# A change to a kernel

A Trainium2 kernel in raw Bass. Each change is traced through the code before it is run; then its result is given, and at the end why.

## The inputs

From the reference program:

~~~python
D_MODEL = 1024
BATCH = 1
SEQ = 512
DEPTH = 1
DEC_BATCH = 8
DEC_SEQ = 8
PAST_LEN = 4096
PAGE_SIZE = 128
M_HEADS = 4
M_DK = D_MODEL // 8
M_DV = D_MODEL // M_HEADS
G_HEADS = 4
G_DK = D_MODEL // 8
G_DV = D_MODEL // G_HEADS
G_RANK = 16
G_TAU = 16.0
D_FF = 2688
CONV_W = 3
PLE_DIM = 256
CHUNK = 64
EPS = 1e-6
MQK_W = M_HEADS * M_DK
MV_W = M_HEADS * M_DV
GK_W = G_HEADS * G_DK
GV_W = G_HEADS * G_DV
IN_SIZES = [MQK_W, MQK_W, MV_W, M_HEADS, M_HEADS, MV_W,
            GK_W, GK_W, GV_W, G_RANK, GV_W,
            D_MODEL, D_MODEL]
N_IN = sum(IN_SIZES)
SPLIT_IDX = [int(v) for v in np.cumsum(IN_SIZES)[:-1]]
kernel_name = "mlstm_gla_gated_hybrid_step"
_drawn_inputs = setup_inputs
def setup_inputs(seed: int = 0) -> dict:
    key = jax.random.key(seed)
    ks = iter(jax.random.split(key, 40))
    def nrm(shape, scale):
        return jax.random.normal(next(ks), shape, jnp.float32) * scale
    def gain(shape):
        return 1.0 + nrm(shape, 0.05)
    d = {}
    d['x_prompt'] = nrm((BATCH, SEQ, D_MODEL), 1.0)
    d['x_sample'] = nrm((DEC_BATCH, DEC_SEQ, D_MODEL), 1.0)
    d['state_mlstm_C'] = nrm((DEPTH, DEC_BATCH, M_HEADS, M_DK, M_DV), 0.05)
    d['state_mlstm_n'] = nrm((DEPTH, DEC_BATCH, M_HEADS, M_DK), 0.5)
    d['state_mlstm_m'] = nrm((DEPTH, DEC_BATCH, M_HEADS), 1.0)
    d['state_gla_S'] = nrm((DEPTH, DEC_BATCH, G_HEADS, G_DK, G_DV), 0.1)
    d['state_ffn_conv'] = nrm((DEPTH, DEC_BATCH, CONV_W - 1, D_FF), 1.0)
    d['p_prompt'] = nrm((DEPTH, BATCH, SEQ, PLE_DIM), 1.0)
    d['p_sample'] = nrm((DEPTH, DEC_BATCH, DEC_SEQ, PLE_DIM), 1.0)
    d['norm_mix_g'] = gain((DEPTH, D_MODEL))
    d['w_in'] = nrm((DEPTH, D_MODEL, N_IN), D_MODEL ** -0.5)
    d['b_mi'] = nrm((DEPTH, M_HEADS), 0.1)
    d['b_mf'] = jnp.linspace(3.0, 6.0, M_HEADS, dtype=jnp.float32)[None, :] + nrm((DEPTH, M_HEADS), 0.1)
    d['g_mnorm'] = gain((DEPTH, MV_W))
    d['w_lr2'] = nrm((DEPTH, G_RANK, GK_W), G_RANK ** -0.5)
    d['b_lr2'] = nrm((DEPTH, GK_W), 0.1)
    d['g_gnorm'] = gain((DEPTH, GV_W))
    d['w_pa'] = nrm((DEPTH, MV_W, D_MODEL), MV_W ** -0.5)
    d['w_pb'] = nrm((DEPTH, GV_W, D_MODEL), GV_W ** -0.5)
    d['w_o'] = nrm((DEPTH, D_MODEL, D_MODEL), 0.5 * D_MODEL ** -0.5)
    d['norm_ffn_g'] = gain((DEPTH, D_MODEL))
    d['w_up'] = nrm((DEPTH, D_MODEL, 2 * D_FF), D_MODEL ** -0.5)
    d['conv_w'] = nrm((DEPTH, CONV_W, D_FF), CONV_W ** -0.5)
    d['conv_b'] = nrm((DEPTH, D_FF), 0.02)
    d['w_down'] = nrm((DEPTH, D_FF, D_MODEL), 0.5 * D_FF ** -0.5)
    d['norm_ple_g'] = gain((DEPTH, D_MODEL))
    d['w_ple_gate'] = nrm((DEPTH, D_MODEL, D_MODEL), D_MODEL ** -0.5)
    d['w_ple_proj'] = nrm((DEPTH, PLE_DIM, D_MODEL), 0.5 * PLE_DIM ** -0.5)
    d['final_norm_g'] = gain((D_MODEL,))
    return d
def setup_inputs(seed=0):
    import zlib
    import numpy as np
    out = dict(_drawn_inputs(seed))
    spreads = {}
    factors = {'g_mnorm': 7.476, 'g_gnorm': 6.989, 'conv_b': 8.0, 'norm_ple_g': 133.857}
    for name, (base, spread) in spreads.items():
        noise = np.random.default_rng([zlib.crc32(name.encode()), seed]).standard_normal(out[name].shape)
        drawn = base * np.exp(spread * noise) if base else spread * noise
        out[name] = __import__('jax').numpy.asarray(drawn.astype(out[name].dtype))
    for name, factor in factors.items():
        out[name] = (out[name] * factor).astype(out[name].dtype)
    return out
~~~

## The kernel

This version passes the check below. Parts that the changes do not touch are left out, as marked.

~~~python
from contextlib import ExitStack
import numpy as np
import concourse.bass as bass
from concourse import mybir
F32 = mybir.dt.float32
F32R = mybir.dt.float32r
I8 = mybir.dt.int8
ALU = mybir.AluOpType
ACT = mybir.ActivationFunctionType
P = 128
D = 1024
KT = D // P
TP, NB, LS = 512, 8, 8
TS = NB * LS
T = TP + TS
HALF = T // 2
EARLY = 6
H = 4
DK, DV = 128, 256
L = 128
NC = TP // L
FF = 2688
FT = FF // P
PLE = 256
PK = PLE // P
RANK = 16
TAU = 16.0
EPS = 1e-6
NY_POOL = 3
NGT = 4
WARM_PRODUCTS = 15
IDLE_PRODUCTS = 7
V_BY_VECTOR = {"mv": (1, 3), "gv": (0, 1, 3)}
UW = 2048
NORM_MIX, NORM_M, NORM_G, NORM_FFN, NORM_PLE, NORM_OUT = range(6)
PROMPT_LEVELS = [64, 32, 16, 8, 4, 2, 1]
SAMPLE_LEVELS = [4, 2, 1]
ZMO, ZGG, ZGA, ZGB = 0, 8, 16, 24
def chunk_span(c):
    return (c * L, L) if c < NC else (TP, TS)
# ... lines 41 to 47 left out
    at = {x: n for n, x in enumerate(units)}
    sched = [("norm_in",)]
    def lo(u):
        if u >= 1 and u + 1 < len(units) and units[u + 1] != ("pgate", 4):
            sched.append(("lo", u + 1))
    def unit(kind, i, after=None, before=()):
# ... lines 54 to 70 left out
    def units_of(kind, n, after):
        for i in range(n):
            unit(kind, i, {0: after.get(2 * i, ()), 1: after.get(2 * i + 1, ())})
# ... lines 74 to 86 left out
    def lpre(c, g):
        return [("lsub", c, g), ("lmul", c, g)]
    def gpre(c):
        return [("gpre", c), ("lsub", c, 0), ("gmul", c), ("lmul", c, 0)]
# ... lines 91 to 134 left out
MID = {("mq", 1, 0): {4: ("rspread", 0)},
       ("up", 0, 0): {KT - 1: ("rsum", 1)}, ("up", 0, 1): {4: ("rspread", 1)},
       ("pgate", 0, 0): {KT: ("rspread", 2)}}
SPANS = [(2 * L, T), (0, 2 * L)]
X_PIECES = [(0, 1), (1, 2), (2, 4), (4, 6), (6, 8)]
SECOND_HALF = {1: 1, 3: 2, 5: 3, 13: 5}
PLE_ORDER = [(0, n) for n in range(KT)] + [(1, (n + 4) % KT) for n in range(KT)]
def chunks_of(n):
    return {3: (2, 3, 4), 4: (0, 1)}.get(n, tuple(range(NC + 1)))
def levels_of(c, g):
    return (PROMPT_LEVELS if c < NC else SAMPLE_LEVELS)[2 * g:2 * g + 2]
def tiles_of(kind, i):
    if kind in ("mv", "gv"):
        return [(kind, (i, c)) for c in range(NC + 1)]
    if kind == "up":
        return [("gate", i), ("val", i)]
    if kind == "down":
        return [("down", i // 2)] if i % 2 else []
    if kind == "pproj":
        return [("pproj", n) for n in range(KT)]
    if kind == "pgate":
        return [("pgate", g) for g in {0: (0, 1), 1: (2, 3), 2: (4, 5, 8, 9), 3: (6, 7, 10, 11),
                                       4: (12, 13), 5: (14, 15)}[i]]
    return [(kind, 2 * i), (kind, 2 * i + 1)]
# ... lines 159 to 174 left out
def build(nc, ins, outs):
# ... lines 176 to 194 left out
    zs = nc.dram_tensor("gate_scratch", [32, P, T], F32).ap()
    hs = nc.dram_tensor("residual_scratch", [KT, P, T], F32).ap()
    with ExitStack() as ctx:
        base = 16512
        where = [base]
        def at(name, shape, dt, offset):
            return nc.alloc_sbuf_tensor_at(name, shape, dt, offset=offset)
        def put(name, shape, dt=F32):
            n = int(np.prod(shape[1:])) * (1 if dt == I8 else 4)
            t = at(name, shape, dt, where[0])
            where[0] += (n + 31) // 32 * 32
            return t
# ... lines 207 to 209 left out
        NMASK = where[0]
# ... lines 211 to 223 left out
        CONVST = where[0]
        convst = put("convst", [P, FT, NB, 2])
        stat = put("stat", [P, 3, NC + 1])
        wraw = put("wraw", [P, 2, UW])
        whi = put("whi", [P, 2, UW], F32R)
        wlo = put("wlo", [P, 2, UW], F32R)
        X = where[0]
        fm = [P, KT, T]
        ahi = at("ahi", fm, F32R, X)
        alo = at("alo", fm, F32R, X + 18432)
        VM = X + 36864
        vm = at("vm", [P, NC + 1, H, DV + 1], F32, VM)
        xT = at("xT", fm, F32, VM)
        VG = VM + 20576
        vg = at("vg", [P, NC + 1, H, DV], F32, VG)
        cst = at("cst", [P, 2, H, DV + 1], F32, VG)
# ... lines 240 to 245 left out
        QM = VG + 20480
# ... lines 247 to 249 left out
        stg = at("stg", [P, 2, T], F32, QM + 9216)
# ... lines 251 to 258 left out
        QG = QM + 18432
# ... lines 260 to 266 left out
        ST = QG + 18432
# ... lines 268 to 278 left out
        QB = G0 + 8192
# ... lines 280 to 285 left out
        MK = QB + 6400 + 1056
# ... lines 287 to 291 left out
        SM = MK + 6912
# ... lines 293 to 306 left out
        gt = at("gt", [P, NGT, T], F32, QG + 9216)
        sgt = at("sgt", [P, T], F32, MK)
        bt_t = at("bt_t", [P, 1, T], F32, MK + 2304)
        merged = at("merged", fm, F32, VM)
        mghi = at("mghi", fm, F32R, VG)
        mglo = at("mglo", fm, F32R, QM)
        xr = at("xr", [P, 2, T], F32, VM)
        hst = at("hst", [P, 2, T], F32, VM + 4608)
        achi = at("achi", [P, FT, T], F32R, X + 36864)
        aclo = at("aclo", [P, FT, T], F32R, X + 36864 + FT * T * 4)
        FS = X + 36864 + 2 * FT * T * 4
        GW = 2 + TP + NB * (2 + LS)
        gbuf = at("gbuf", [P, GW], F32, FS)
        cv = at("cv", [P, GW], F32, FS + 2400)
        sg = at("sg", [P, GW], F32, FS + 4800)
        vrs = at("vrs", [P, T], F32, FS + 7200)
        af = at("af", [P, T], F32, FS + 9504)
        acc = at("acc", [P, T], F32, FS + 11808)
        sq2 = at("sq2", [P, T], F32, FS + 14112)
        rsv = at("rsv", [P, T], F32, FS + 16416)
        convout = at("convout", [P, FT, 2 + 2 * NB], F32, FS + 18720)
        sqp = [sq2, af]
        h2 = at("h2", fm, F32, X)
        h3 = at("h3", fm, F32, X + 18432)
        ehi = at("ehi", fm, F32R, X + 36864)
        elo = at("elo", fm, F32R, X + 36864 + 18432)
        pj = at("pj", fm, F32, X + 36864 * 2)
        praw = at("praw", [P, PK, T], F32, X + 18432)
# ... lines 335 to 338 left out
        ps = ctx.enter_context(nc.psum_tensor("ps", [P, 2, 2, 512], F32))
        aux = ctx.enter_context(nc.psum_tensor("aux", [P, 4, 512], F32))
        def sem(name):
            return ctx.enter_context(nc.semaphore(name))
        def sems(name, n):
            return [sem(f"{name}{i}") for i in range(n)]
# ... lines 345 to 353 left out
        split_hi = sem("split_hi")
        split_lo = sem("split_lo")
        half_done = sem("half_done")
        tile_ready = sem("tile_ready")
        tile_free = sems("tile_free", 2)
# ... lines 359 to 434 left out
        xr_in = sems("xr_in", 2)
        h_pre = sem("h_pre")
        c_hi = sem("c_hi")
        c_lo = sem("c_lo")
        hs_out = sems("hs_out", 2)
        ff_g = sem("ff_g")
        ff_cv = sem("ff_cv")
        ff_sg = sem("ff_sg")
        ff_pre = sem("ff_pre")
        ff_hi = sem("ff_hi")
        ff_lo = sem("ff_lo")
        h2_in = sem("h2_in")
        h2_new = sem("h2_new")
# ... lines 448 to 462 left out
        block = ctx.enter_context(nc.Block())
        def two(ap):
            return ap.rearrange("p (a b) -> p a b", a=2)
        def tile(t):
            return ps[:, t % 2, :, 0:HALF]
        def bcast(ap, n, where_):
            shape = list(ap.shape)
            return ap.unsqueeze(where_).broadcast_to(shape[:where_] + [n] + shape[where_:])
        def f32(ap):
            return ap.bitcast(F32)
        def pair_no(which, p):
            return 2 * (which == "g") + p
        ST_LOADED = [16, 80, 96, 160]
        def hm_of(x, k):
            return x[k // 4][:, k % 4, :]
        def both_of(k):
            x, k0 = both[0 if k < 4 else 1 if k < 6 else 2]
            return x[:, k - k0, :]
        def half_of(e):
            return slice(TS * e, TS * (e + 1))
# ... lines 483 to 493 left out
        def m1_no(c):
            return (c + 1) % (NC + 1)
        def pair_of(which):
            return (qt_s, ktok_s, att_s, kh_s, v2_s) if which == "m" else (qt, ktok, att, kh, v2)
        def xl_buffer(c, g, n):
            return (xl01[:, 0], xl01[:, 1], xl2[:, 0], xl3[:, 0])[2 * (g % 2) + n]
# ... lines 500 to 544 left out
        NCONST = 11 * 16
        def raw_count(u):
            return 16 * (u // 2 + 1)
        def width(u):
            kind, i = units[u]
            if kind == "down":
                return 11 * P if i % 2 == 0 else 10 * P
            return UW
        def used(eng, u):
            kind, i = units[u]
            if kind == "down" and i % 2 == 0:
                eng.wait_ge(half_done, i // 2 + 1)
            else:
                eng.wait_ge(tile_ready, tiles_until[u])
        @block.gpsimd
        def _(pool):
            pool.wait_ge(rs_ready, 5)
            lo, hi = SPANS[1]
            for k, (_, n) in enumerate(PLE_ORDER[KT:KT + NY_POOL]):
                pool.wait_ge(y_pre, k + 1)
                nc.gpsimd.tensor_tensor(yt[:, n, lo:hi], yt[:, n, lo:hi], rsv[:, lo:hi], ALU.mult)\
                    .then_inc(yp_ready, 1)
        @block.tensor
        def _(pe):
            def bank(j):
                if use_of[j] > 1:
                    pe.wait_ge(aux_free[bank_of[j]], use_of[j] - 1)
                return aux[:, bank_of[j], :]
            def slot(t):
                if t >= 2:
                    pe.wait_ge(tile_free[t % 2], t // 2)
# ... lines 576 to 607 left out
            def rows_of(x):
                return lambda k: x[:, k, :]
            def mid_stage(s):
                (rsum if s[0] == "rsum" else rspread)(s[1])
            def product(t, blocks, hi, lo, s, start=True, stop=True, ready=None, mid={}, low_part=None):
                for n, (col, k) in enumerate(blocks):
                    if n in mid:
                        mid_stage(mid[n])
                    if ready:
                        for q, before in ready:
                            pe.wait_ge(q, before + k + 1)
                    first, last = start and n == 0, stop and n == len(blocks) - 1
                    wh, wl = whi[:, s, col:col + P], wlo[:, s, col:col + P]
                    for x, w, f, e in ((hi, wh, first, False), (lo, wh, False, False), (hi, wl, False, last)):
                        if w is wl and low_part:
                            continue
                        for a in range(2):
                            mm = nc.tensor.matmul(ps[:, t % 2, a, 0:HALF], w, x(k)[:, a * HALF:(a + 1) * HALF],
                                                  start=f, stop=e)
                if low_part:
                    pe.wait_ge(split_lo, low_part)
                    for n, (col, k) in enumerate(blocks):
                        for a in range(2):
                            mm = nc.tensor.matmul(ps[:, t % 2, a, 0:HALF], wlo[:, s, col:col + P],
                                                  hi(k)[:, a * HALF:(a + 1) * HALF],
                                                  start=False, stop=n == len(blocks) - 1)
                if stop:
                    mm.then_inc(tile_ready, 1)
                if len(blocks) in mid:
                    mid_stage(mid[len(blocks)])
                return mm
            def span_product(t, place, s, low_part, ready=None, mid={}):
                (lo, hi), m = SPANS[place[0]], place[1] % 2
                out = ps[:, t % 2, 0, 0:hi - lo]
                if low_part is None:
                    for k in range(KT):
                        for q, before in ready or ():
                            pe.wait_ge(q, before + k + 1)
                        col = (2 * k + m) * P
                        wh, wl = whi[:, s, col:col + P], wlo[:, s, col:col + P]
                        for x, w, f, e in ((ehi, wh, k == 0, False), (elo, wh, False, False),
                                           (ehi, wl, False, k == KT - 1)):
                            mm = nc.tensor.matmul(out, w, x[:, k, lo:hi], start=f, stop=e)
                else:
                    for k in range(KT):
                        col = (2 * k + m) * P
                        nc.tensor.matmul(out, whi[:, s, col:col + P], ehi[:, k, lo:hi], start=k == 0, stop=False)
                        nc.tensor.matmul(out, whi[:, s, col:col + P], elo[:, k, lo:hi], start=False, stop=False)
                    pe.wait_ge(split_lo, low_part)
                    for k in range(KT):
                        col = (2 * k + m) * P
                        mm = nc.tensor.matmul(out, wlo[:, s, col:col + P], ehi[:, k, lo:hi],
                                              start=False, stop=k == KT - 1)
                mm.then_inc(tile_ready, 1)
                if KT in mid:
                    mid_stage(mid[KT])
            def first_unit(t):
                for k in range(KT):
# ... lines 666 to 681 left out
                    for n in range(2):
# ... lines 683 to 687 left out
                        if k == KT - 1:
                            mm.then_inc(tile_ready, 1)
            pe.wait_ge(ones_set, 1)
            for _ in range(WARM_PRODUCTS):
                nc.tensor.matmul(ps[:, 1, 1, 0:P], ones[:, :], ones[:, :], start=True, stop=True)
            counts = {"lv": 0}
            for s in sched:
                j, t = job_at[s], tile_at.get(s)
                if s[0] == "unit":
                    u = s[1]
                    kind, i = units[u]
                    if u:
                        pe.wait_ge(split_hi, u + 1)
                    if kind == "down":
                        pe.wait_ge(split_lo, u + 1)
                    if kind == "down" and i % 2 == 0:
                        slot(t)
                        product(t, [(b * P, b) for b in range(11)], rows_of(achi), rows_of(aclo), u % 2, stop=False,
                                ready=((ff_hi, 0), (ff_lo, 0)) if i == 0 else None).then_inc(half_done, 1)
                elif s[0] == "tile":
                    u, n = s[1:]
                    kind, i = units[u]
                    w = u % 2
                    mid = MID.get((kind, i, n), {})
# ... lines 712 to 716 left out
                    elif kind in ("mv", "gv"):
# ... lines 718 to 729 left out
                        if n == 0:
                            pe.wait_ge(split_lo, u + 1)
                        for k in range(KT):
                            for x in passes[1]:
                                mm = nc.tensor.matmul(out, x[:, k] if x is not None else both_of(k), wlo[:, w, k * DV:(k + 1) * DV],
                                                      start=False, stop=k == KT - 1)
                        mm.then_inc(tile_ready, 1)
                    elif kind == "down":
                        product(t, [(b * P, 11 + b) for b in range(10)], rows_of(achi), rows_of(aclo), w, start=False,
                                ready=((ff_hi, 0), (ff_lo, 0)) if i == 1 else None)
                    elif kind == "pproj":
                        pe.wait_ge(p_hi, PK)
                        pe.wait_ge(p_lo, PK)
                        product(t, [(k * D + n * P, k) for k in range(PK)], rows_of(phi), rows_of(plo), w,
                                low_part=u + 1 if n == 0 else None)
                    elif kind == "pgate":
                        low = u + 1 if n == 0 and i > 0 else None
                        if i == 0 and n == 0:
                            pe.wait_ge(split_lo, u + 1)
                        span_product(t, PLE_ORDER[tiles_of(kind, i)[n][1]], w, low, ((e_hi, 0), (e_lo, 0)) if (i, n) == (0, 0) else None, mid)
                    else:
                        hi, lo, ready = {
                            "pa": (lambda k: hm_of(hmhi, k), lambda k: hm_of(hmlo, k), ((bt_hi, 0), (bt_lo, 0))),
                            "pb": (rows_of(ahi), rows_of(alo), ((bt_hi, KT), (bt_lo, KT))),
                            "wo": (rows_of(mghi), rows_of(mglo), ((mg_hi, 0), (mg_lo, 0))),
                            "up": (rows_of(ahi), rows_of(alo), ((c_hi, 0), (c_lo, 0))),
                        }.get(kind, (rows_of(ahi), rows_of(alo), None))
                        if kind in ("pa", "pb") and i == 0:
                            first = [(k * 2 * P + n * P, k) for k in range(EARLY)]
                            pe.wait_ge(split_lo, u + 1)
                            product(t, first, hi, lo, w, stop=False, ready=ready)
                            for n2 in range(2) if n == 1 else ():
# ... lines 762 to 766 left out
                        if ready:
                            pe.wait_ge(split_lo, u + 1)
                        product(t, [(k * 2 * P + n * P, k) for k in range(KT)], hi, lo, w, ready=ready, mid=mid,
                                low_part=u + 1 if n == 0 and not ready else None)
# ... lines 771 to 947 left out
        def _(dve):
            V = nc.vector
            n_step = [0]
            def link(ins):
                n_step[0] += 1
                ins.then_inc(dve_step, 1)
                dve.wait_ge(dve_step, n_step[0])
            def job(j):
                dve.wait_ge(aux_ready, j + 1)
                return aux[:, bank_of[j], :]
            def free(ins, j):
                ins.then_inc(aux_free[bank_of[j]], 1)
# ... lines 960 to 963 left out
            V.memset(rscol[:, :], 1.0)
            link(V.memset(rowc[:, :, :], 0.0))
            V.memset(reset[:, 0:TP:L], 0.0)
            V.memset(reset[:, TP:T:LS], 0.0).then_inc(init_done, 1)
            dve.wait_ge(init_done, 1)
            lv = 0
            ng = {"gt": 0, "stg": 0, "tn": 0, "vs": 0}
            def lo_part(u):
                s, n = u % 2, width(u)
                dve.wait_ge(split_hi, u + 1)
                V.tensor_tensor(wlo[:, s, 0:n], wraw[:, s, 0:n], f32(whi[:, s, 0:n]), ALU.subtract)\
                    .then_inc(split_lo, 1)
            def lo_half(u, half):
                s, n = u % 2, width(u) // 2
                cols = slice(half * n, (half + 1) * n)
                dve.wait_ge(split_hi, u + 1)
                i = V.tensor_tensor(wlo[:, s, cols], wraw[:, s, cols], f32(whi[:, s, cols]), ALU.subtract)
                if half == 1:
                    i.then_inc(split_lo, 1)
            def rsum(n, j):
                ms, y, t = stat[:, 0, :], rscol[:, :] if n == 0 else stat[:, 1, :], stat[:, 2, :]
# ... lines 985 to 1011 left out
            def rspread(n, j):
# ... lines 1013 to 1024 left out
                dve.sem_inc(rs_ready, 1)
            def split_lo_of(dst, src, hi, done):
                V.tensor_tensor(dst, src, f32(hi), ALU.subtract).then_inc(done, 1)
            def add_square(n, x):
                if n == 0:
                    link(V.tensor_tensor(acc[:, :], x, x, ALU.mult))
                else:
                    link(V.tensor_tensor(sq2[:, :], x, x, ALU.mult))
                    i = V.tensor_tensor(acc[:, :], acc[:, :], sq2[:, :], ALU.add)
                    if n == KT - 1:
                        i.then_inc(sq_sum, 1)
                    else:
                        link(i)
            def evac(kind, i, t):
                dve.wait_ge(tile_ready, t + 1)
                full, fr = tile(t), tile_free[t % 2]
                if kind in ("mq", "mk", "gq", "gk"):
                    dst = {"mq": mq, "mk": mk, "gq": gq, "gk": gk}[kind][:, i, :]
                    c = DK ** -0.5 if kind in ("mk", "gq") else 1.0
                    ins_ = V.scalar_tensor_tensor(two(dst), full, c, two(rs[:, :]), ALU.mult, ALU.mult)
                    ins_.then_inc(fr, 1)
                    dve.wait_ge(fr, t // 2 + 1)
                    dve.sem_inc(fm_ready, 1)
                elif kind in ("mo", "gg", "ga", "gb"):
                    k = ng["stg"]
                    ng["stg"] += 1
                    if k >= 2:
                        dve.wait_ge(stg_out[k % 2], 16 * (k // 2))
                    V.tensor_tensor(two(stg[:, k % 2, :]), full, two(rs[:, :]), ALU.mult).then_inc(fr, 1)
                elif kind == "pa":
                    g = gt_take()
                    V.tensor_tensor(two(merged[:, i, :]), full, two(gt[:, g % NGT, :]), ALU.mult).then_inc(fr, 1)
                    dve.wait_ge(fr, t // 2 + 1)
                    dve.sem_inc(gt_used, 1)
                elif kind == "pb":
# ... lines 1060 to 1062 left out
                    g = gt_take()
                    V.tensor_tensor(two(gt[:, g % NGT, :]), full, two(gt[:, g % NGT, :]), ALU.mult).then_inc(fr, 1)
                    dve.wait_ge(fr, t // 2 + 1)
                    link(V.tensor_tensor(merged[:, i, :], merged[:, i, :], gt[:, g % NGT, :], ALU.add))
                    dve.sem_inc(gt_used, 1)
# ... lines 1068 to 1070 left out
                elif kind == "wo":
# ... lines 1072 to 1074 left out
                    x = hst[:, i % 2, :]
                    V.tensor_tensor(two(x), full, two(xr[:, i % 2, :]), ALU.add).then_inc(fr, 1)
                    dve.wait_ge(fr, t // 2 + 1)
                    dve.sem_inc(h_pre, 1)
                    add_square(i, x)
                    dve.wait_ge(c_hi, i + 1)
                    V.scalar_tensor_tensor(alo[:, i, :], x, gains[:, NORM_FFN, i:i + 1], f32(ahi[:, i, :]),
                                           ALU.mult, ALU.subtract).then_inc(c_lo, 1)
                elif kind == "gate":
                    if i >= 1:
                        dve.wait_ge(ff_g, 2 * i)
                    p0, p1 = ps[:, t % 2, 0, :], ps[:, t % 2, 1, :]
                    n1 = TP - HALF
                    tail = gbuf[:, 2 + TP:].rearrange("p (b s) -> p b s", s=2 + LS)
                    if i == 0:
                        dve.wait_ge(convst_in, 16)
                        V.memset(gbuf[:, 0:2], 0.0)
                    V.tensor_copy(tail[:, :, 0:2], convst[:, i, :, :])
                    V.tensor_tensor(gbuf[:, 2:2 + HALF], p0[:, 0:HALF], rsv[:, 0:HALF], ALU.mult)
                    V.tensor_tensor(gbuf[:, 2 + HALF:2 + TP], p1[:, 0:n1], rsv[:, HALF:TP], ALU.mult)
                    V.tensor_tensor(tail[:, :, 2:], p1[:, n1:HALF].rearrange("p (b s) -> p b s", s=LS),
                                    rsv[:, TP:].rearrange("p (b s) -> p b s", s=LS), ALU.mult).then_inc(fr, 1)
                    dve.wait_ge(fr, t // 2 + 1)
                    dve.sem_inc(ff_g, 1)
                    n = GW - 2
                    c = cv[:, 2:]
                    link(V.tensor_scalar(c, gbuf[:, 2:], convw[:, 2, i:i + 1], convb[:, i:i + 1], ALU.mult, ALU.add))
                    link(V.scalar_tensor_tensor(c, gbuf[:, 1:1 + n], convw[:, 1, i:i + 1], c, ALU.mult, ALU.add))
                    V.scalar_tensor_tensor(c, gbuf[:, 0:n], convw[:, 0, i:i + 1], c, ALU.mult, ALU.add)\
                        .then_inc(ff_cv, 1)
                elif kind == "val":
                    V.tensor_tensor(two(vrs[:, :]), full, two(rsv[:, :]), ALU.mult).then_inc(fr, 1)
                    dve.wait_ge(ff_sg, i + 1)
                    link(V.tensor_tensor(cv[:, 2:], cv[:, 2:], sg[:, 2:], ALU.mult))
                    dve.wait_ge(fr, t // 2 + 1)
                    tail = cv[:, 2 + TP:].rearrange("p (b s) -> p b s", s=2 + LS)
                    V.tensor_tensor(af[:, 0:TP], cv[:, 2:2 + TP], vrs[:, 0:TP], ALU.mult)
                    V.tensor_tensor(af[:, TP:].rearrange("p (b s) -> p b s", s=LS), tail[:, :, 2:],
                                    vrs[:, TP:].rearrange("p (b s) -> p b s", s=LS), ALU.mult).then_inc(ff_pre, 1)
                    dve.wait_ge(ff_hi, i + 1)
                    split_lo_of(aclo[:, i, :], af[:, :], achi[:, i, :], ff_lo)
                    dve.wait_ge(ff_lo, i + 1)
                elif kind == "down":
                    if i == 0:
                        dve.wait_ge(p_hi, PK)
                        V.tensor_tensor(plo[:, :, :], praw[:, :, :], f32(phi[:, :, :]), ALU.subtract)\
                            .then_inc(p_lo, PK)
                        dve.wait_ge(h2_in, 16)
                    x = h2[:, i, :]
                    V.tensor_tensor(two(x), full, two(x), ALU.add).then_inc(fr, 1)
                    dve.wait_ge(fr, t // 2 + 1)
                    dve.sem_inc(h2_new, 1)
                    add_square(i, x)
                elif kind == "pproj":
                    if i < KT // 2:
                        V.tensor_copy(two(pj[:, i, :]), full).then_inc(fr, 1)
                    dve.wait_ge(e_hi, i + 1)
                    V.scalar_tensor_tensor(elo[:, i, :], h2[:, i, :], gains[:, NORM_PLE, i:i + 1],
                                           f32(ehi[:, i, :]), ALU.mult, ALU.subtract).then_inc(e_lo, 1)
                elif kind == "pgate":
# ... lines 1135 to 1137 left out
                    V.tensor_tensor(sgp[:, g % 2, 0:hi - lo], ps[:, t % 2, 0, 0:hi - lo], rsv[:, lo:hi], ALU.mult)\
                        .then_inc(fr, 1)
                    dve.wait_ge(fr, t // 2 + 1)
                    dve.sem_inc(pg_pre, 1)
                    if g in SECOND_HALF:
# ... lines 1143 to 1153 left out
            def merge_ple(g):
                n, (lo, hi) = PLE_ORDER[g][1], SPANS[g // KT]
                x = sgp[:, g % 2, 0:hi - lo]
                if g == 0:
                    dve.wait_ge(pj_ready, KT // 2)
                dve.wait_ge(pg_sig, g + 1)
                link(V.tensor_tensor(x, x, pj[:, n, lo:hi], ALU.mult))
                V.tensor_tensor(h3[:, n, lo:hi], x, h2[:, n, lo:hi], ALU.add).then_inc(h3_new, 1)
# ... lines 1162 to 1174 left out
            def yout(n):
                lo, hi = SPANS[0]
                V.scalar_tensor_tensor(yt[:, n, lo:hi], h3[:, n, lo:hi], gains[:, NORM_OUT, n:n + 1],
                                       rsv[:, lo:hi], ALU.mult, ALU.mult).then_inc(y_ready, 1)
            def gt_take():
                k = ng["gt"]
                ng["gt"] += 1
                dve.wait_ge(gt_sig, k + 1)
                return k
            def tnorm(which, c):
# ... lines 1185 to 1188 left out
                S = [nsm[:, k, 0:hn] for k in range(6)]
# ... lines 1190 to 1207 left out
            def tnorm_apply(which, c):
# ... lines 1209 to 1211 left out
                S = [nsm[:, k, 0:hn] for k in range(6)]
# ... lines 1213 to 1227 left out
            for s in sched:
# ... lines 1229 to 1323 left out
                elif s[0] == "rows" and s[1] == 0:
                    dve.wait_ge(const_in, NCONST)
                    dve.wait_ge(misc_rows, 48)
                    R = [x[:, :] for x in rowt]
# ... lines 1328 to 1358 left out
                    def spread(dst, row, k):
                        for lo, hi, n, w, c0 in ((0, TP, NC, L, 0), (TP, T, NB, LS, NC)):
                            V.tensor_tensor(dst[:, lo:hi].rearrange("p (c s) -> p c s", s=w),
                                            row[:, lo:hi].rearrange("p (c s) -> p c s", s=w),
                                            bcast(rowc[:, k, c0:c0 + n], w, 2), ALU.add)
# ... lines 1364 to 1524 left out
                        def late(x):
                            return x.rearrange("p h (b s) -> p h b s", s=2 * w)[:, :, :, w:]
# ... lines 1527 to 1637 left out
        def _(act):
            A = nc.scalar
            n_step = [0]
            def link(ins):
                n_step[0] += 1
                ins.then_inc(act_step, 1)
                act.wait_ge(act_step, n_step[0])
            def hi_part(u):
                s, n = u % 2, width(u)
                act.wait_ge(raw_in[s], raw_count(u))
                if u >= 2:
                    used(act, u - 2)
                A.activation(whi[:, s, 0:n], wraw[:, s, 0:n], ACT.Copy).then_inc(split_hi, 1)
            def root(src, dst, done):
                A.activation(dst, src, ACT.Sqrt).then_inc(done, 1)
            gate_use = []
            for s in sched:
                if s[0] == "bt":
                    gate_use.append(((ZMO if s[1] == "m" else ZGG) + s[2], s[1] == "g"))
                elif s[0] == "tile" and units[s[1]][0] in ("pa", "pb"):
                    kind, i = tiles_of(*units[s[1]])[s[2]]
                    gate_use.append(((ZGA if kind == "pa" else ZGB) + i, False))
            ng = {"gt": 0, "gl": 0, "stg": 0, "tn": 0, "lv": 0}
            def gate_load():
                k = ng["gl"]
                if k >= len(gate_use):
                    return
                ng["gl"] += 1
                if k >= NGT:
                    act.wait_ge(gt_used, k - NGT + 1)
                z = gate_use[k][0]
                act.wait_ge(stg_out[z % 2], 16 * (z // 2 + 1))
                act.dma_start(gt[:, k % NGT, :], zs[z, :, :]).then_inc(gt_in[k % NGT], 16)
            def gate_sigmoid():
                k = ng["gt"]
                ng["gt"] += 1
                act.wait_ge(gt_in[k % NGT], 16 * (k // NGT + 1))
                silu = gate_use[k][1]
                if silu:
                    m = sum(x[1] for x in gate_use[:k])
                    if m:
                        act.wait_ge(silu_used, m)
                A.activation(sgt[:, :] if silu else gt[:, k % NGT, :], gt[:, k % NGT, :], ACT.Sigmoid).then_inc(gt_sig, 1)
            def square(g):
                n, (lo, hi) = PLE_ORDER[g][1], SPANS[g // KT]
# ... lines 1683 to 1693 left out
            def state_load(q):
                if q == 2:
                    for k in range(4):
                        act.wait_ge(st_out[0][k], 16 * 2)
                    act.wait_ge(cp_out, 32)
                src = ins["C_in"] if q < 2 else ins["S_in"]
                for e in range(2):
                    act.dma_start(st[e][:, :, 0:DV], src[2 * (q % 2) + e, :, :, :]).then_inc(st_in[e], 16)
            def state_reload(q, i):
                src = ins["C_in"] if q < 2 else ins["S_in"]
                for e in range(2):
                    act.wait_ge(st_out[e][i], 16 * q)
                    act.dma_start(st[e][:, i:NB:4, 0:DV], src[2 * (q % 2) + e, :, i:NB:4, :]).then_inc(st_in[e], 16)
            def copy_out(j, dst, src_p, wd):
                act.wait_ge(aux_ready, j + 1)
                i = A.activation(dst, aux[0:src_p, bank_of[j], 0:wd], ACT.Copy)
                i.then_inc(aux_free[bank_of[j]], 1)
                act.wait_ge(aux_free[bank_of[j]], use_of[j])
                act.sem_inc(h_out, 1)
# ... lines 1713 to 1718 left out
            for s in sched:
                j, t = job_at[s], tile_at.get(s)
                if s[0] == "norm_in":
                    for n, (k0, k1) in enumerate(X_PIECES):
                        act.wait_ge(x_in[n], 16)
                        for k in range(k0, k1):
                            A.activation(ahi[:, k, :], xT[:, k, :], ACT.Copy, scale=gains[:, NORM_MIX, k:k + 1])\
                                .then_inc(a_hi, 1)
                            if k == 0:
                                act.wait_ge(raw_first, 16)
                                A.activation(whi[:, 0, 0:UW // 2], wraw[:, 0, 0:UW // 2], ACT.Copy).then_inc(hi_first, 1)
                            elif k == 3:
                                act.wait_ge(raw_in[0], 16)
                                A.activation(whi[:, 0, UW // 2:], wraw[:, 0, UW // 2:], ACT.Copy).then_inc(split_hi, 1)
                    for k in range(KT):
                        if k >= 2:
# ... lines 1735 to 1741 left out
                        hi_part(u + 1)
                elif s[0] == "split":
                    hi_part(s[1])
                elif s[0] == "tile":
                    kind, i = tiles_of(*units[s[1]])[s[2]]
                    tt = t
                    if kind in ("mv", "gv"):
                        h, c = i
                        if c in V_BY_VECTOR[kind]:
                            continue
                        t0, ln = chunk_span(c)
                        if kind == "mv" and h == 0 and c == 0:
                            act.wait_ge(a_lo, KT)
# ... lines 1755 to 1761 left out
                        if kind == "mv" and h == 0 and c == 2:
                            state_load(0)
                        act.wait_ge(tile_ready, tt + 1)
                        if c == NC:
                            if h:
# ... lines 1767 to 1771 left out
                        A.activation(dst, ps[:, tt % 2, 0, 0:DV], ACT.Copy, scale=rscol[:, c:c + 1])\
                            .then_inc(tile_free[tt % 2], 1)
                        act.wait_ge(tile_free[tt % 2], tt // 2 + 1)
                        act.sem_inc(v_ready, 1)
# ... lines 1776 to 1967 left out
def pack(w, width):
    k, n = w.shape
    v = w.reshape(k // P, P, n // width, width).transpose(2, 1, 0, 3)
    return np.ascontiguousarray(v).reshape(n // width, P, k // P * width)
def vec(g):
    return np.ascontiguousarray(g.reshape(-1, P).T)
# ... lines 1974 to 1988 left out
def kernel(x_prompt, x_sample, state_mlstm_C, state_mlstm_n, state_mlstm_m, state_gla_S,
# ... lines 1990 to 1995 left out
    def tokens(p, s):
        x = np.concatenate([a(p).reshape(TP, -1), a(s).reshape(TS, -1)], axis=0)
        return np.ascontiguousarray(x.T.reshape(-1, P, T).transpose(1, 0, 2))
# ... lines 1999 to 2001 left out
    col = {n: w[:, o[k]:o[k + 1]] for k, n in enumerate(
        ("mq", "mk", "mv", "mi", "mf", "mo", "gq", "gk", "gv", "glr", "gg", "ga", "gb"))}
# ... lines 2004 to 2007 left out
    up = a(w_up)[0].reshape(D, 2, FT, P).transpose(0, 2, 1, 3).reshape(D, 2 * FF)
# ... lines 2009 to 2028 left out
    ins = {n: nc.dram_tensor(f"in_{n}", x.shape, mybir.dt.from_np(x.dtype), kind="ExternalInput").ap()
# ... lines 2030 to 2032 left out
    outs = {n: nc.dram_tensor(f"out_{n}", s, F32, kind="ExternalOutput").ap() for n, s in shapes.items()}
# ... lines 2034 to 2047 left out
~~~

## The check

Each version is built for the chip and then run in the instruction-level simulator with its race detector on. The run must end, and the outputs must be finite and agree with the reference within bounds. A version can fail by a data race, a semaphore race, a deadlock, NaN or inf, wrong values, a read of memory that it has not written, or a refusal by the build. The simulator fills memory that was never written with NaN and refuses most reads of bytes that still belong to an earlier tile.

## Change 1, to the kernel above

~~~diff
--- before.py
+++ after.py
@@ -14,6 +14,7 @@
 TS = NB * LS
 T = TP + TS
 HALF = T // 2
+WIDE = 256
 EARLY = 6
 H = 4
 DK, DV = 128, 256
@@ -229,8 +230,8 @@
         wlo = put("wlo", [P, 2, UW], F32R)
         X = where[0]
         fm = [P, KT, T]
-        ahi = at("ahi", fm, F32R, X)
-        alo = at("alo", fm, F32R, X + 18432)
+        apair = at("apair", [P, 2, KT, T], F32R, X)
+        ahi, alo = apair[:, 0], apair[:, 1]
         VM = X + 36864
         vm = at("vm", [P, NC + 1, H, DV + 1], F32, VM)
         xT = at("xT", fm, F32, VM)
@@ -312,8 +313,8 @@
         mglo = at("mglo", fm, F32R, QM)
         xr = at("xr", [P, 2, T], F32, VM)
         hst = at("hst", [P, 2, T], F32, VM + 4608)
-        achi = at("achi", [P, FT, T], F32R, X + 36864)
-        aclo = at("aclo", [P, FT, T], F32R, X + 36864 + FT * T * 4)
+        acpair = at("acpair", [P, 2, FT, T], F32R, X + 36864)
+        achi, aclo = acpair[:, 0], acpair[:, 1]
         FS = X + 36864 + 2 * FT * T * 4
         GW = 2 + TP + NB * (2 + LS)
         gbuf = at("gbuf", [P, GW], F32, FS)
@@ -325,6 +326,7 @@
         sq2 = at("sq2", [P, T], F32, FS + 14112)
         rsv = at("rsv", [P, T], F32, FS + 16416)
         convout = at("convout", [P, FT, 2 + 2 * NB], F32, FS + 18720)
+        wide = at("wide", [P, WIDE], F32, FS + 20256)
         sqp = [sq2, af]
         h2 = at("h2", fm, F32, X)
         h3 = at("h3", fm, F32, X + 18432)
@@ -438,6 +440,8 @@
         c_lo = sem("c_lo")
         hs_out = sems("hs_out", 2)
         ff_g = sem("ff_g")
+        wide_ready = sem("wide_ready")
+        wide_used = sem("wide_used")
         ff_cv = sem("ff_cv")
         ff_sg = sem("ff_sg")
         ff_pre = sem("ff_pre")
@@ -636,6 +640,24 @@
                 if len(blocks) in mid:
                     mid_stage(mid[len(blocks)])
                 return mm
+            def wide_product(t, blocks, pair, s, start=True, stop=True, ready=None, mid={}):
+                low_half, rest = ps[:, t % 2, 0, 0:WIDE], ps[:, t % 2, 1, 0:T - WIDE]
+                side_by_side = ps[:, t % 2, 0, :].rearrange("p (e c) -> p e c", e=2)
+                for n, (col, k) in enumerate(blocks):
+                    if n in mid:
+                        mid_stage(mid[n])
+                    for q, before in ready or ():
+                        pe.wait_ge(q, before + k + 1)
+                    first, last = start and n == 0, stop and n == len(blocks) - 1
+                    wh, wl = whi[:, s, col:col + P], wlo[:, s, col:col + P]
+                    nc.tensor.matmul(rest, wh, pair[:, 0, k, WIDE:], start=first, stop=False)
+                    nc.tensor.matmul(rest, wh, pair[:, 1, k, WIDE:], start=False, stop=False)
+                    nc.tensor.matmul(side_by_side, wh, pair[:, :, k, 0:WIDE], start=first, stop=False)
+                    nc.tensor.matmul(rest, wl, pair[:, 0, k, WIDE:], start=False, stop=last)
+                    mm = nc.tensor.matmul(low_half, wl, pair[:, 0, k, 0:WIDE], start=False, stop=last)
+                if stop:
+                    mm.then_inc(tile_ready, 1)
+                return mm
             def span_product(t, place, s, low_part, ready=None, mid={}):
                 (lo, hi), m = SPANS[place[0]], place[1] % 2
                 out = ps[:, t % 2, 0, 0:hi - lo]
@@ -702,7 +724,7 @@
                         pe.wait_ge(split_lo, u + 1)
                     if kind == "down" and i % 2 == 0:
                         slot(t)
-                        product(t, [(b * P, b) for b in range(11)], rows_of(achi), rows_of(aclo), u % 2, stop=False,
+                        wide_product(t, [(b * P, b) for b in range(11)], acpair, u % 2, stop=False,
                                 ready=((ff_hi, 0), (ff_lo, 0)) if i == 0 else None).then_inc(half_done, 1)
                 elif s[0] == "tile":
                     u, n = s[1:]
@@ -735,7 +757,7 @@
                                                       start=False, stop=k == KT - 1)
                         mm.then_inc(tile_ready, 1)
                     elif kind == "down":
-                        product(t, [(b * P, 11 + b) for b in range(10)], rows_of(achi), rows_of(aclo), w, start=False,
+                        wide_product(t, [(b * P, 11 + b) for b in range(10)], acpair, w, start=False,
                                 ready=((ff_hi, 0), (ff_lo, 0)) if i == 1 else None)
                     elif kind == "pproj":
                         pe.wait_ge(p_hi, PK)
@@ -748,11 +770,16 @@
                             pe.wait_ge(split_lo, u + 1)
                         span_product(t, PLE_ORDER[tiles_of(kind, i)[n][1]], w, low, ((e_hi, 0), (e_lo, 0)) if (i, n) == (0, 0) else None, mid)
                     else:
+                        if kind == "up":
+                            wide_product(t, [(k * 2 * P + n * P, k) for k in range(KT)], apair, w,
+                                         ready=((c_hi, 0), (c_lo, 0)) if (i, n) == (0, 0) else None, mid=mid)
+                            if KT in mid:
+                                mid_stage(mid[KT])
+                            continue
                         hi, lo, ready = {
                             "pa": (lambda k: hm_of(hmhi, k), lambda k: hm_of(hmlo, k), ((bt_hi, 0), (bt_lo, 0))),
                             "pb": (rows_of(ahi), rows_of(alo), ((bt_hi, KT), (bt_lo, KT))),
                             "wo": (rows_of(mghi), rows_of(mglo), ((mg_hi, 0), (mg_lo, 0))),
-                            "up": (rows_of(ahi), rows_of(alo), ((c_hi, 0), (c_lo, 0))),
                         }.get(kind, (rows_of(ahi), rows_of(alo), None))
                         if kind in ("pa", "pb") and i == 0:
                             first = [(k * 2 * P + n * P, k) for k in range(EARLY)]
@@ -967,7 +994,7 @@
             V.memset(reset[:, TP:T:LS], 0.0).then_inc(init_done, 1)
             dve.wait_ge(init_done, 1)
             lv = 0
-            ng = {"gt": 0, "stg": 0, "tn": 0, "vs": 0}
+            ng = {"gt": 0, "stg": 0, "tn": 0, "vs": 0, "wide": 0}
             def lo_part(u):
                 s, n = u % 2, width(u)
                 dve.wait_ge(split_hi, u + 1)
@@ -1035,6 +1062,18 @@
                         i.then_inc(sq_sum, 1)
                     else:
                         link(i)
+            def add_wide(dst, t):
+                ng["wide"] += 1
+                dve.wait_ge(wide_ready, ng["wide"])
+                V.tensor_tensor(dst, ps[:, t % 2, 0, 0:WIDE], wide[:, :], ALU.add).then_inc(tile_free[t % 2], 1)
+                dve.wait_ge(tile_free[t % 2], t // 2 + 1)
+                dve.sem_inc(wide_used, 1)
+            def fr_wide(dst, x, t):
+                ng["wide"] += 1
+                dve.wait_ge(wide_ready, ng["wide"])
+                V.tensor_tensor(dst, x, wide[:, :], ALU.add).then_inc(tile_free[t % 2], 1)
+                dve.wait_ge(tile_free[t % 2], t // 2 + 1)
+                dve.sem_inc(wide_used, 1)
             def evac(kind, i, t):
                 dve.wait_ge(tile_ready, t + 1)
                 full, fr = tile(t), tile_free[t % 2]
@@ -1083,18 +1122,17 @@
                 elif kind == "gate":
                     if i >= 1:
                         dve.wait_ge(ff_g, 2 * i)
-                    p0, p1 = ps[:, t % 2, 0, :], ps[:, t % 2, 1, :]
-                    n1 = TP - HALF
+                    rest = ps[:, t % 2, 1, 0:T - WIDE]
                     tail = gbuf[:, 2 + TP:].rearrange("p (b s) -> p b s", s=2 + LS)
                     if i == 0:
                         dve.wait_ge(convst_in, 16)
                         V.memset(gbuf[:, 0:2], 0.0)
                     V.tensor_copy(tail[:, :, 0:2], convst[:, i, :, :])
-                    V.tensor_tensor(gbuf[:, 2:2 + HALF], p0[:, 0:HALF], rsv[:, 0:HALF], ALU.mult)
-                    V.tensor_tensor(gbuf[:, 2 + HALF:2 + TP], p1[:, 0:n1], rsv[:, HALF:TP], ALU.mult)
-                    V.tensor_tensor(tail[:, :, 2:], p1[:, n1:HALF].rearrange("p (b s) -> p b s", s=LS),
-                                    rsv[:, TP:].rearrange("p (b s) -> p b s", s=LS), ALU.mult).then_inc(fr, 1)
-                    dve.wait_ge(fr, t // 2 + 1)
+                    V.tensor_tensor(gbuf[:, 2 + WIDE:2 + TP], rest[:, 0:TP - WIDE], rsv[:, WIDE:TP], ALU.mult)
+                    V.tensor_tensor(tail[:, :, 2:], rest[:, TP - WIDE:].rearrange("p (b s) -> p b s", s=LS),
+                                    rsv[:, TP:].rearrange("p (b s) -> p b s", s=LS), ALU.mult)
+                    add_wide(gbuf[:, 2:2 + WIDE], t)
+                    link(V.tensor_tensor(gbuf[:, 2:2 + WIDE], gbuf[:, 2:2 + WIDE], rsv[:, 0:WIDE], ALU.mult))
                     dve.sem_inc(ff_g, 1)
                     n = GW - 2
                     c = cv[:, 2:]
@@ -1103,10 +1141,11 @@
                     V.scalar_tensor_tensor(c, gbuf[:, 0:n], convw[:, 0, i:i + 1], c, ALU.mult, ALU.add)\
                         .then_inc(ff_cv, 1)
                 elif kind == "val":
-                    V.tensor_tensor(two(vrs[:, :]), full, two(rsv[:, :]), ALU.mult).then_inc(fr, 1)
+                    V.tensor_tensor(vrs[:, WIDE:], ps[:, t % 2, 1, 0:T - WIDE], rsv[:, WIDE:], ALU.mult)
+                    add_wide(vrs[:, 0:WIDE], t)
+                    V.tensor_tensor(vrs[:, 0:WIDE], vrs[:, 0:WIDE], rsv[:, 0:WIDE], ALU.mult)
                     dve.wait_ge(ff_sg, i + 1)
                     link(V.tensor_tensor(cv[:, 2:], cv[:, 2:], sg[:, 2:], ALU.mult))
-                    dve.wait_ge(fr, t // 2 + 1)
                     tail = cv[:, 2 + TP:].rearrange("p (b s) -> p b s", s=2 + LS)
                     V.tensor_tensor(af[:, 0:TP], cv[:, 2:2 + TP], vrs[:, 0:TP], ALU.mult)
                     V.tensor_tensor(af[:, TP:].rearrange("p (b s) -> p b s", s=LS), tail[:, :, 2:],
@@ -1121,8 +1160,9 @@
                             .then_inc(p_lo, PK)
                         dve.wait_ge(h2_in, 16)
                     x = h2[:, i, :]
-                    V.tensor_tensor(two(x), full, two(x), ALU.add).then_inc(fr, 1)
-                    dve.wait_ge(fr, t // 2 + 1)
+                    V.tensor_tensor(x[:, WIDE:], ps[:, t % 2, 1, 0:T - WIDE], x[:, WIDE:], ALU.add)
+                    link(V.tensor_tensor(x[:, 0:WIDE], x[:, 0:WIDE], ps[:, t % 2, 0, 0:WIDE], ALU.add))
+                    fr_wide(x[:, 0:WIDE], x[:, 0:WIDE], t)
                     dve.sem_inc(h2_new, 1)
                     add_square(i, x)
                 elif kind == "pproj":
@@ -1657,7 +1697,7 @@
                 elif s[0] == "tile" and units[s[1]][0] in ("pa", "pb"):
                     kind, i = tiles_of(*units[s[1]])[s[2]]
                     gate_use.append(((ZGA if kind == "pa" else ZGB) + i, False))
-            ng = {"gt": 0, "gl": 0, "stg": 0, "tn": 0, "lv": 0}
+            ng = {"gt": 0, "gl": 0, "stg": 0, "tn": 0, "lv": 0, "wide": 0}
             def gate_load():
                 k = ng["gl"]
                 if k >= len(gate_use):
@@ -1745,6 +1785,12 @@
                 elif s[0] == "tile":
                     kind, i = tiles_of(*units[s[1]])[s[2]]
                     tt = t
+                    if kind in ("gate", "val", "down"):
+                        act.wait_ge(tile_ready, t + 1)
+                        if ng["wide"]:
+                            act.wait_ge(wide_used, ng["wide"])
+                        ng["wide"] += 1
+                        A.activation(wide[:, :], ps[:, t % 2, 0, WIDE:], ACT.Copy).then_inc(wide_ready, 1)
                     if kind in ("mv", "gv"):
                         h, c = i
                         if c in V_BY_VECTOR[kind]:
~~~

### Trace

1. The hunks, in order.
- `WIDE = 256` is added.
- `apair` [P,2,KT,T] replaces `ahi`/`alo`.
- `acpair` [P,2,FT,T] replaces `achi`/`aclo`.
- `wide` [P,256] is placed at FS+20256.
- Semaphores `wide_ready` and `wide_used` are added.
- `wide_product` writes banks (t%2,0) and (t%2,1).
- Both down halves use `wide_product`.
- Up tiles use `wide_product` and then `continue`; the "up" dictionary entry goes.
- DVE gets `ng["wide"]`, `add_wide` and `fr_wide`; the gate, val and down evacuations are rewritten.
- ACT gets `ng["wide"]` and a copy of columns 256:512 of bank (t%2,0) for gate, val and down tiles.

2. Do the paired tensors keep the old addresses? One plane of `apair` is 8·576·4 = 18432 bytes, so `alo` stays at X+18432. One plane of `acpair` is 21·576·4 = 48384 bytes, so `aclo` stays at X+36864+FT·T·4. Writers still use the names `ahi`, `alo`, `achi` and `aclo`, now views of the pair. Same bytes.

3. Does `wide` touch `convout`? `convout` is 21·18·4 = 1512 bytes from FS+18720, so it ends at FS+20232. `wide` covers FS+20256 to FS+21280. FS is X+133632, so `wide` ends at X+154912. Growth is about 1 KiB and the constants before X are partly left out, so no total can be formed. `wide` is first written after the first up tile, long after the mixing phase. The users of the region at SM are left out, so older aliases there cannot be listed.

4. Is the arithmetic of `wide_product` right? `rest` is bank 1, columns 0:320, tokens 256..575. It receives wh·hi (start), wh·lo and wl·hi. `side_by_side` is bank 0 as 2×256: columns 0:256 get wh·hi and 256:512 get wh·lo. `low_half` then adds wl·hi. The output is 512 fp32, one bank, within the limit. The first start clears the bank's bits and writes every column of it, so later products accumulate. In the down pair, `start=False` for blocks 11..20 continues the group. Bank 0 low plus bank 0 high is the complete sum, and the values close on the line `V.tensor_tensor(dst, ps[:, t % 2, 0, 0:WIDE], wide[:, :], ALU.add)`.

5. Does the handshake on `wide` hold? On trip 1 ACT skips the `wide_used` wait, writes and raises `wide_ready` to 1; DVE waits for 1, reads, and after `tile_free` raises `wide_used` to 1. On trip 2 ACT waits for `wide_used` 1. With 21 gate, 21 val and 8 down tiles, trip 50 waits for 49 and raises to 50. Each semaphore has one incrementing engine. `tile_free` gets one increment per tile, after `wide_ready`, so ACT's PSUM read precedes reuse of the slot.

6. Can this deadlock? In gate, ACT's copy needs only `tile_ready` and the previous use. DVE then gets `wide_ready`. The visible `ff_sg` wait in val comes after DVE's wide add. In down i=0 DVE waits for `p_hi` before the wide add; ACT's copy does not need that add. The sched order is partly left out, but no cycle appears in the printed lines.

7. What waits leave with the removed up path? Formerly an up tile with a non-empty `ready` ran this: `if ready: pe.wait_ge(split_lo, u + 1)`, and one with n == 0 and no `ready` got the wait through `low_part=u + 1`. Now the up branch ends in `continue` before that line. `wide_product` has no `split_lo` wait, and its `ready` holds only `c_hi` and `c_lo`, only for (0,0). At ("unit", u) PE waits for `split_hi`; the `split_lo` wait there is limited by `if kind == "down"`. Yet the product reads `wl = wlo[:, s, col:col + P]` from its first block.

8. Does something else order `wlo`? DVE writes it in `lo_part(u)` or `lo_half(u, half)`, after `split_hi` reaches u+1, the same event that lets PE into the unit. So `split_hi` releases both writer and reader. The remaining candidate is the slot wait: tile (u,0) waits for evacuation of tile t-2, which is (u-1,0). That covers the writes only if DVE issues `lo` for u before that evacuation. With `lo` between the two evacuations of unit u-1, nothing covers it: the DVE order is evac(u-1,0), lo(u), evac(u-1,1), and PE starts after the first. The position is in the partly left-out `unit`. Other kinds use `low_part=u + 1 if n == 0`, a real wait for tile 0 after the high products, and none for tile 1; that fits the between-tiles placement. For (0,0), `c_lo` ≥ 1 at k=0 is an early wo evacuation and does not cover the last `lo` either. This is a probable SBUF race, not proved from printed lines alone.

9. Do ACT and DVE meet in a PSUM bank? In gate and val, DVE first reads bank (t%2,1) while ACT reads (t%2,0). DVE's bank 0 read sits behind `dve.wait_ge(wide_ready, ng["wide"])`. These are disjoint in time.

10. Down differs. After `tile_ready`, DVE issues the read of bank 1 and then `link(V.tensor_tensor(x[:, 0:WIDE], x[:, 0:WIDE], ps[:, t % 2, 0, 0:WIDE], ALU.add))`. The `wide_ready` wait is only in the following `fr_wide`. ACT, released by the same `tile_ready`, runs `A.activation(wide[:, :], ps[:, t % 2, 0, WIDE:], ACT.Copy)` on that same bank and all quadrants. For the down tiles after i=0, nothing orders the two reads. The Trainium skill's PSUM page says different columns do not help: ScalarE read with VectorE read on one bank and quadrant raises `PSUM_COLLISION`. The preceding bank 1 read of 320 columns delays DVE, but that is timing, not order.

11. Same-engine DVE hazards: gate's multiply follows the `tile_free` wait and is linked; val's unlinked `vrs` multiply is followed by the linked `cv` multiply, which finishes later on the strict FIFO. In down the linked add precedes `fr_wide`, whose completion is awaited before `add_square`. The operands are one PSUM input and one SBUF input, legal for VectorE; ACT reads PSUM and writes SBUF, also legal.

12. Weighing. Values, counts and addresses close. Two ordering gaps remain: the up tiles read `wlo` without `split_lo`, met first if `lo` lies between tiles, and the down tiles after i=0 let ACT and DVE read one bank unordered, which is certain from printed lines. Both are unordered accesses, so a data race is the forecast.

Verdict before the run: it fails with a data race (chance of passing: 12 in 100).

### Result

The version failed with a data race.

~~~text
RaceCondition: Single-core race (core 0)
READ(wlo_69) without proper synchronization with prior op WRITE(wlo_69) which is DVE instruction #868, but this READ is only synchronized with DVE instructions through #864.
Prior Instruction I-11739 : DVE TensorTensor wait:S[split_hi]>=45 out=[dt.float32r@wlo_69_set:[[4096, 128], [1, 2048]]] in=[dt.float32@wraw_67_set:[[4096, 128], [1, 2048]], dt.float32@whi_68_set:[[4096, 128], [1, 2048]]] op=AluOpType.subtract  update:S[split_lo]++1
Current Instruction I-6372 :  PE Matmult out=[dt.float32@ps_set+512:[[2048, 128], [1, 320]]] in=[dt.float32r@apair_70_set+256:[[9216, 128], [1, 320]], dt.float32r@wlo_69_set:[[4096, 128], [1, 128]]] start_tensor_calc=False stop_tensor_calc=False tile_size=(128, 128) tile_position=(0, 0) 
~~~

## Trying a fix

Steps 7 and 8 found this fault. PE I-6372 reads wlo_69 knowing DVE only through #864, while DVE #868, I-11739, writes the slot after `S[split_hi]>=45` and raises `split_lo`. The up branch needs `split_lo` at u+1 again; step 10's down-tile bank collision also needs a `wide_ready` wait.

~~~diff
--- before.py
+++ after.py
@@ -772,4 +772,5 @@
                     else:
                         if kind == "up":
+                            pe.wait_ge(split_lo, u + 1)
                             wide_product(t, [(k * 2 * P + n * P, k) for k in range(KT)], apair, w,
                                          ready=((c_hi, 0), (c_lo, 0)) if (i, n) == (0, 0) else None, mid=mid)
@@ -1162,4 +1163,5 @@
                     x = h2[:, i, :]
                     V.tensor_tensor(x[:, WIDE:], ps[:, t % 2, 1, 0:T - WIDE], x[:, WIDE:], ALU.add)
+                    dve.wait_ge(wide_ready, ng["wide"] + 1)
                     link(V.tensor_tensor(x[:, 0:WIDE], x[:, 0:WIDE], ps[:, t % 2, 0, 0:WIDE], ALU.add))
                     fr_wide(x[:, 0:WIDE], x[:, 0:WIDE], t)
~~~

The up wait is the one that the passing kernel had before the product of up tile (0,0), now set before every up product, so each `wlo` read follows its write without a new cycle. In down, ACT's copy finishes before DVE reads bank 0, and that copy needs only `tile_ready` and the previous `wide_used`. The counts of `ng["wide"]` stay equal. The main remaining risk is that left-out allocations overlap `wide`, either before the up tiles or during the down tiles; a pass is more likely than not. Chance of passing: 75 in 100.

The patched version passed the check.

The run confirms that the version with both hunks passes; it was not run on a chip. Waiting for `split_lo` cures the `wlo` race and restores the order of the passing kernel; at n=1 the wait repeats n=0's. The down wait gives up any overlap of ACT's copy with DVE's bank 0 add, and makes the wait in `fr_wide` redundant. No run tested either hunk alone, so no run shows that the down hunk is needed; it rests on step 10, which argues the collision from the printed lines.

## Why change 1 failed

A read must be ordered after the write: PE may read `wlo` only once something that it waited for is ordered after the subtraction's completion. `split_lo` counts that completion. That rule is the message's. Before the change, the non-empty `ready` of up tile (0,0) brought `if ready: pe.wait_ge(split_lo, u + 1)` before the product, and the other up tiles with n == 0 waited through `low_part=u + 1` before their low products.

A chip could be harmed: the Trainium skill's architecture page says engines run in parallel and meet only through semaphores, so PE could load old or half-written low parts.

The trace in hindsight. Steps 7 and 8 decided it, and they hold.

Step 8 rested on the left-out `unit` for the place of `lo`. The message settles that this write was not covered. Its likely place is between the last two wo evacuations, the (0,0) case that the step named.

Step 10's second fault, DVE and ACT reading one PSUM bank unordered, was reported in neither run. The patched version does not have it: DVE waits for `wide_ready` before any bank 0 read of a gate, val or down tile.

To carry over. When one kind of tile moves to its own product routine and leaves the shared path by `continue`, list the waits on that path and, for each, find what now orders the access that it guarded. A wait can drop out where an earlier wait already covers it, as with `c_hi` and `c_lo` after tile (0,0) here. A wait for an event that only releases the writer does not cover the writer's completion.
